# A change to a kernel

A Trainium2 kernel in Tile. Each change is traced through the code before it is run; then its result is given, and at the end why.

## The inputs

From the reference program:

~~~python
D_MODEL = 1024
BATCH = 1
SEQ = 128
DEPTH = 1
DEC_BATCH = 1
DEC_SEQ = 512
PAST_LEN = 128
GRID_W = 64
D_A = 512
NH_A = 4
DH_A = D_A // NH_A
CHUNK = 128
D_B = 512
CONV_W = 31
D_FF = 2816
FFN_CONV = 3
N_MOD = 6
SPLIT_SIZES = (D_A, D_A, D_A, D_A, NH_A, NH_A, NH_A, NH_A, 2 * D_B, D_MODEL, D_MODEL)
IN_COLS = 4 * D_A + 4 * NH_A + 2 * D_B + 2 * D_MODEL
FORGET_BIAS = 3.0
EPS = 1e-6
kernel_name = "hybrid_mlstm_conformer_dit_step"
_first_inputs = setup_inputs
_narrow_inputs = setup_inputs
~~~

The reference program's inputs, by name, type and shape:

~~~text
x_prompt: float32 [1, 128, 1024]
x_sample: float32 [1, 512, 1024]
c: float32 [1, 1024]
state_C: float32 [1, 1, 2, 4, 128, 128]
state_n: float32 [1, 1, 2, 4, 128]
state_m: float32 [1, 1, 2, 4]
c_ctx: float32 [1024]
w_ada: float32 [1, 1024, 6144]
b_ada: float32 [1, 6144]
norm1_g: float32 [1, 1024]
w_in: float32 [1, 1024, 5136]
b_in: float32 [1, 5136]
mlstm_norm_g: float32 [1, 512]
w_proj_a: float32 [1, 512, 1024]
conv_dw_w: float32 [1, 31, 512]
conv_dw_b: float32 [1, 512]
conv_ln_g: float32 [1, 512]
conv_ln_b: float32 [1, 512]
w_proj_b: float32 [1, 512, 1024]
w_out: float32 [1, 1024, 1024]
norm2_g: float32 [1, 1024]
w_up: float32 [1, 1024, 5632]
ffn_dw_w: float32 [1, 3, 3, 2816]
ffn_dw_b: float32 [1, 2816]
w_down: float32 [1, 2816, 1024]
final_norm_g: float32 [1024]
~~~

## The kernel

This version passes the check below. Parts that the changes do not touch are left out, as marked.

~~~python
from contextlib import ExitStack
import numpy as np
import concourse.bass as bass
import concourse.tile as tile
from concourse import mybir
from concourse._compat import with_exitstack
F32 = mybir.dt.float32
F32R = mybir.dt.float32r
BF16 = mybir.dt.bfloat16
AF = mybir.ActivationFunctionType
ALU = mybir.AluOpType
P = 128
D = 1024
KD = D // P
NCTX = 128
NLAT = 512
T = NCTX + NLAT
TH = T // 2
NH = 4
NCH = T // P
CONV_W = 31
PADW = 15
TF = 656
# ... lines 24 to 31 left out
QS = float(P) ** -0.5
# ... lines 33 to 35 left out
for _name, _w in [("c", 16), ("b_ada", 48), ("norm1_g", 8), ("b_q", 4), ("b_k", 4), ("b_o", 4), ("b_gi", 1),
# ... lines 37 to 40 left out
    _n += _w
NCOLS = _n
NSEL = 128 + 128 + 4 + 8 + 8
NMASK = 2 * 128
# ... lines 45 to 67 stand in the diff
        b += [("pb", k, m) for k in range(4)]
    for nm in ("woA", "woB"):
        b += [(nm, k, m) for m in range(8) for k in range(KD)]
    for nm in ("upA", "upB"):
        b += [(nm, k, m) for m in (0, NF, 1) for k in range(KD)]
    b += [("up", k, NF + 1) for k in range(KD)]
    for i, (fs, ks) in enumerate(zip(UPS, DNS)):
# ... lines 75 to 77 left out
        for nm, npre in (("dn", 2),) if i == 0 else (("dnA", 3), ("dnB", 0)):
            b += [(nm, f, m) for m in range(npre) for f in ks[:-1]]
            b += [(nm, ks[-1], m) for m in range(npre)]
            b += [(nm, f, m) for m in range(npre, 8) for f in ks]
    return b
BLOCKS = _blocks()
GB = 8
# ... lines 85 to 146 stand in the diff
    ctx: ExitStack,
    tc: tile.TileContext,
    xT: bass.AP,
    cols_d: bass.AP,
# ... lines 151 to 157 left out
    cst_d: bass.AP,
    yT: bass.AP,
    ocst: bass.AP,
    om: bass.AP,
# ... lines 162 to 170 stand in the diff
    wp = ctx.enter_context(tc.tile_pool(name="wp", bufs=3))
    sm = ctx.enter_context(tc.tile_pool(name="sm", bufs=2))
    pools = {}
    def psum_pools(nmm, nps):
        if pools:
            pools["stack"].close()
        pools["stack"] = st = ExitStack()
        pools["mm"] = st.enter_context(tc.tile_pool(name=f"mm{nmm}", bufs=nmm, space=bass.MemoryType.PSUM))
        pools["ps"] = st.enter_context(tc.tile_pool(name=f"ps{nps}", bufs=nps, space=bass.MemoryType.PSUM))
    psum_pools(2, 4)
    ctx.enter_context(tc.manual_schedule())
    first = ExitStack()
    adp = first.enter_context(tc.tile_pool(name="adp", bufs=6))
    def A(shape, dt=F32, name="a"):
        return ap.tile(shape, dt, tag="A", name=name)
    def small(shape, name):
        if shape[1] >= 64:
            return A(shape, name=name)
        return sm.tile(shape, F32, tag=name, name=name)
    def mm_ps():
        return pools["mm"].tile([P, 2, 512], F32, tag="mm", name="mm")
    def ps():
        return pools["ps"].tile([P, 512], F32, tag="ps", name="ps")
    def halves(t):
        return t[:, 0:T].rearrange("p (h n) -> p h n", h=2)
# ... lines 196 to 199 left out
    ident = sel[:, 0:128]
    adasel = sel[:, 128:256]
    sel8 = sel[:, 260:268]
    def col(name, i=0):
        a = _COLS[name][0] + i
        return cols[:, a:a + 1]
    def colr(name):
        a, b = _COLS[name]
        return cols[:, a:b]
    bidx = {b: i for i, b in enumerate(BLOCKS)}
    stage = {}
    ready = {}
# ... lines 212 to 226 left out
        ready[g] = (hi, lo)
    state = {"g": -1}
    def W(b, width=P):
# ... lines 230 to 237 left out
        hi, lo = ready[g]
        return hi[:, o * P:o * P + width], lo[:, o * P:o * P + width]
    def three(out, whl, xhl, first, last):
        (wh, wl), (xh, xl) = whl, xhl
        for o, s in out:
            PE.matmul(o, lhsT=wh, rhs=xh[:, s], start=first, stop=False)
        for o, s in out:
# ... lines 245 to 251 stand in the diff
        for i, k in enumerate(ks):
            three(outs, W((mat, k, m)), xs[i], first and i == 0, last and i == len(ks) - 1)
        return pt
    def split(src, name, hi=None, lo=None):
        hi = A([P, T], F32R, name + "h") if hi is None else hi
        lo = A([P, T], F32R, name + "l") if lo is None else lo
        S.activation(hi, src, AF.Copy)
        V.tensor_sub(lo, src, hi.bitcast(F32))
        return hi, lo
    ones32 = cp.tile([P, 32], F32, name="ones32")
    V.memset(ones32, 1.0)
    epsc = cp.tile([P, 1], F32, name="epsc")
    V.memset(epsc, EPS)
    bgrp = T // 4
    def colsum_into(pc, tile_, n, first, last):
# ... lines 267 to 273 stand in the diff
            pt = ps()
            for j in range(2):
                g = 2 * h + j
# ... lines 277 to 283 stand in the diff
        S.activation(y, src, AF.Sqrt, scale=scale, bias=epsc)
        v = small([P, w], name + "v")
        V.tensor_scalar(v, src, scale, EPS, op0=ALU.mult, op1=ALU.add)
        V.reciprocal(y, y)
        t = small([P, w], name + "t")
        V.tensor_mul(t, y, y)
        V.scalar_tensor_tensor(t, t, -0.5, v, op0=ALU.mult, op1=ALU.mult)
        V.scalar_tensor_tensor(y, t, 1.5, y, op0=ALU.add, op1=ALU.mult)
        return y
# ... lines 293 to 312 left out
    V.tensor_scalar(sc_pad[:, :, 0:2], th.rearrange("p (k c) -> p k c", c=2), 0.5, None, op0=ALU.mult)
    mods = cp.tile([P, 48, 2], F32, name="mods")
    sc1p = cp.tile([P, 8], F32, name="sc1p")
    V.tensor_scalar(sc1p, colr("b_ada")[:, 8:16], 1.0, None, op0=ALU.add)
    halfc = cp.tile([P, 40], F32, name="halfc")
    HC = {}
    o = 0
    for nm in ("b_ua", "b_ub", "b_o", "mlstm_g", "ln_g", "ln_b", "b_ga", "b_gb"):
        a, b = _COLS[nm]
# ... lines 322 to 329 stand in the diff
    ada1_load(2)
    load(1)
    sqrt_table()
    pc = ps()
    for j in range(KD):
        sq = A([P, T], name="sq")
        S.activation(sq, x[j], AF.Square)
        colsum_into(pc, sq, bgrp, j == 0, j == KD - 1)
    r1 = rstd(pc[:, 0:bgrp], bgrp, 1.0 / D, "rs")
# ... lines 339 to 346 left out
    hs = []
# ... lines 348 to 385 left out
    pu = [[t[:, h, 0:TH] for h in range(2)] for t in pu] + [[ps()[:, 0:TH] for h in range(2)]]
    for j in range(KD + 1):
        if j < KD:
            if j > 0:
                mrows.append(ada1(j))
                ada1_mods(j, mrows[j])
            first_h(j)
            if 0 < j < KD - 3:
                ada1_load(j + 3)
# ... lines 395 to 403 stand in the diff
            for h in range(2):
                S.activation(y[:, HALF[h]], pa[h], AF.Identity, scale=0.5, bias=hcol("b_ua", m))
        else:
            S.activation(halves(y), pa[:, :, 0:TH], AF.Identity, scale=0.5, bias=hcol("b_ua", m))
        return y
    def glu_b(m, y, pb):
        t = A([P, T], name="gt")
        if isinstance(pb, list):
            for h in range(2):
                S.activation(t[:, HALF[h]], pb[h], AF.Tanh, scale=0.5, bias=hcol("b_ub", m))
# ... lines 414 to 434 left out
    def add_conv(m, g):
        for j in [MID] + [j for j in range(CONV_W) if j != MID]:
            od.later("conv", lambda m=m, g=g, j=j: conv_tap(m, g, j), m % 2)
# ... lines 438 to 440 left out
    for m in range(1, 4):
        y = y1 if m == 1 else glu_a(m, mtile("u", m, range(KD), hs))
        pb = mtile("u", m + 4, range(KD), hs)
        add_conv(m, glu_b(m, y, pb))
    modp = cp.tile([P, 32, 2, 2], F32, name="modp")
    cb = []
# ... lines 447 to 455 stand in the diff
                cb.append(t)
    adq = {}
    def ada_load(n):
        if n < 64:
            t, i = divmod(n, 2)
            st = sp.tile([P, 512], F32, tag="ad", name="ad", bufs=2)
            Q.dma_start(st, ada2_d[t, :, 512 * i:512 * i + 512])
            adq[n] = st
    def ada_tile(n, c):
# ... lines 465 to 468 left out
        junk = sm.tile([P, 512], BF16, tag="junk", name="junk", bufs=1)
        V.scalar_tensor_tensor(junk, st, 1.0, cb[2 * c + i], op0=ALU.mult, op1=ALU.mult,
                               accum_out=modp[:, t, i, c:c + 1])
        if c == 1:
            adq.pop(n)
            ada_load(n + 2)
    def ada_done(a, b):
# ... lines 476 to 504 stand in the diff
    for k in range(KD):
        w = W(("v", k, 0), 512)
        for c in range(NCH):
            tok = slice(c * P, (c + 1) * P)
            three([(pv[c], slice(0, 512))], (hs[k][0][:, tok], hs[k][1][:, tok]), w, k == 0, k == KD - 1)
    for c in range(NCH):
        V.tensor_tensor(va[c][:, :, 0:P], pv[c].rearrange("p (a b) -> p a b", a=NH),
                        vb.rearrange("p (a b) -> p a b", a=NH), op=ALU.add)
    pg = mtile("g", 0, range(KD), hs)
    GR = 64
    FW, BW = slice(0, 4), slice(32, 36)
    ca = cp.tile([P, NCH, P], F32, name="ca")
    ej = cp.tile([P, NCH, GR], F32, name="ej")
    decb = cp.tile([P, 8, NCH], F32, name="decb")
    ones64 = cp.tile([GR, P], F32, name="ones64")
    V.memset(ones64, 1.0)
    MR = A([P, T], F32R, name="MR")
    IR = A([P, T], F32R, name="IR")
    def gates():
# ... lines 524 to 529 left out
        S.activation(az, az, AF.Exp, scale=-1.0)
        S.activation(az, az, AF.Ln, bias=1.0)
        V.tensor_sub(lf, lf, az)
        keep = A([GR, T], name="keep")
        G.memset(keep, 1.0)
        for c in range(NCH):
            G.memset(keep[FW, c * P:c * P + 1], 0.0)
            G.memset(keep[BW, c * P + P - 1:c * P + P], 0.0)
        bc = A([GR, T], name="bc")
        G.memset(bc, 0.0)
        dd = A([GR, T], name="dd")
        G.memset(dd, 0.0)
# ... lines 542 to 548 stand in the diff
        V.tensor_sub(arow, gi, bc)
        for c in range(2, NCH):
# ... lines 551 to 557 stand in the diff
        V.tensor_tensor_scan(M[BW, P - 1::-1], dd[BW, P - 1::-1], arow[BW, P - 1::-1], 0.0,
                             op0=ALU.add, op1=ALU.max)
        V.tensor_tensor_scan(M[BW, T - 1:P - 1:-1], dd[BW, T - 1:P - 1:-1], arow[BW, T - 1:P - 1:-1], m0[BW],
                             op0=ALU.add, op1=ALU.max)
        M3 = M.rearrange("p (c l) -> p c l", l=P)
        b3 = bc.rearrange("p (c l) -> p c l", l=P)
        mp = small([GR, NCH], "mp")
        ml = small([GR, NCH], "ml")
        bl = small([GR, NCH], "bl")
        G.memset(mp, 0.0)
        G.memset(ml, 0.0)
        G.memset(bl, 0.0)
# ... lines 570 to 572 left out
        me = small([GR, NCH], "me")
        V.tensor_add(me, ml, bl)
        V.tensor_copy(mp[FW, 1:2], m0[FW])
        V.tensor_copy(mp[FW, 2:NCH], me[FW, 1:NCH - 1])
# ... lines 577 to 583 stand in the diff
        V.tensor_add(mj, bc, M)
        inter = A([GR, T], name="inter")
        V.tensor_tensor(inter.rearrange("p (c l) -> p c l", l=P), mp[:, :].unsqueeze(2).to_broadcast([GR, NCH, P]),
                        M3, op=ALU.subtract)
        S.activation(inter, inter, AF.Exp)
        dec = small([GR, NCH], "dec")
        V.tensor_sub(dec, mp, ml)
        S.activation(dec, dec, AF.Exp)
        for src, dst in ((M, MR), (inter, IR)):
            V.tensor_copy(dst[0:GR, :], src)
            V.tensor_sub(dst[GR:P, :], src, dst[0:GR, :].bitcast(F32))
# ... lines 595 to 601 stand in the diff
            PE.transpose(pt[:, P:P + GR], mj[:, c * P:(c + 1) * P], ident[0:GR, 0:GR])
# ... lines 603 to 615 stand in the diff
    Q.dma_start(mk0, mask_d)
    maskb = cp.tile([P, 2, 4, P], BF16, name="maskb")
    for d in range(2):
        V.tensor_copy(maskb[:, d], mk0[:, d * P:(d + 1) * P].unsqueeze(1).to_broadcast([P, 4, P]))
    identb = cp.tile([P, P], BF16, name="identb")
# ... lines 621 to 773 stand in the diff
            for h in range(2):
                s = slice(2 * nz * h, 2 * nz * (h + 1))
# ... lines 776 to 785 stand in the diff
                s = slice(2 * nz * h, 2 * nz * (h + 1))
                V.tensor_mul(z[m][:, s], z[m][:, s], rb[h])
            V.tensor_scalar(z[m], z[m], hcol("ln_g", m), hcol("ln_b", m), op0=ALU.mult, op1=ALU.add)
            t = A([P, TF], name="zt")
            S.activation(t, z[m], AF.Tanh)
            y = A([P, T], name="zy")
            V.scalar_tensor_tensor(y[:, 0:NCTX], t[:, 0:NCTX], 1.0, z[m][:, 0:NCTX], op0=ALU.add, op1=ALU.mult)
# ... lines 793 to 827 stand in the diff
                tag = ("g1", "m2", "m2", "g2")[n // 16]
                for c in range(2):
                    od.later(tag, lambda n=n, c=c: ada_tile(n, c))
                for n1, a, b in ((15, 0, 8), (47, 8, 24), (63, 24, 32)):
                    if n == n1:
                        od.later(tag, lambda a=a, b=b: ada_done(a, b))
        sg = [sgt.pop(("ga", m)), sgt.pop(("gb", m))]
        for i, (nm, src) in enumerate((("pa", hA), ("pb", zs))):
# ... lines 836 to 842 stand in the diff
    PIECES = [[(0, 0, NCTX), (1, NCTX, TH)], [(1, TH, T)]]
    def mhalf(mat, m, ks, xs, h, pt=None, first=True, last=True):
        pt = mm_ps()[:, h, 0:TH] if pt is None else pt
        for i, k in enumerate(ks):
            three([(pt, HALF[h])], W((mat, k, m)), xs[i], first and i == 0, last and i == len(ks) - 1)
        return pt
    def residual(xj, pt, gate, h):
        for c, a, b in PIECES[h]:
            V.scalar_tensor_tensor(xj[:, a:b], pt[:, a - h * TH:b - h * TH], gate[:, c:c + 1], xj[:, a:b],
# ... lines 852 to 858 left out
    hgrp = TH // 4
    def norm_add(m, h, pc):
        sq = A([P, TH], name="sq2")
        S.activation(sq, x2[m][:, HALF[h]], AF.Square)
        pend.append((sq, pc, m))
    def norm_flush():
        while pend:
            sq, pc, m = pend.pop(0)
            colsum_into(pc, sq, hgrp, m == 0, m == 7)
    def bcast_half(r):
        pt = ps()
# ... lines 870 to 876 stand in the diff
    def norm2(h, pc):
        if h == 0:
            od.need("m2")
            V.tensor_scalar(a2, mods[:, 32:40, :], 1.0, None, op0=ALU.add)
            V.tensor_mul(a2, a2, colr("norm2_g").unsqueeze(2).to_broadcast([P, 8, 2]))
# ... lines 882 to 888 stand in the diff
            t = A([P, TH], name="h2")
            V.tensor_mul(t, x2[j][:, s], rb)
            for c, a, b in PIECES[h]:
                V.tensor_scalar(t[:, a - h * TH:b - h * TH], t[:, a - h * TH:b - h * TH], a2[:, j, c:c + 1],
# ... lines 893 to 899 stand in the diff
    t_n2 = []
    for h in range(2):
        pc2 = None
        for m in range(8):
            pt = mhalf(("woA", "woB")[h], m, range(KD), mg, h)
            if m == 0:
                pc2 = ps()
# ... lines 907 to 921 left out
    def ffn_gate(f, pgt):
# ... lines 923 to 926 left out
        acc = A([P, TF], name="acc")
# ... lines 928 to 956 left out
    for h in range(2):
        if h == 1:
            od.finish(t_n2[1])
        for pt, m in zip(pts, first3):
            mhalf(("upA", "upB")[h], m, range(KD), h2, h, pt=pt[:, h, 0:TH])
            if h == 1 and m == 0:
                ge0 = ffn_gate(0, pt)
            if h == 1 and m == NF:
                ffn_act(0, ge0, pt)
# ... lines 966 to 975 stand in the diff
        else:
            pt = mtile("dn", m, ks, [acts[f] for f in ks])
        for h in range(2):
            residual(x2[m], pt[:, h, 0:TH], g2c[:, m, :], h)
    for f in ks:
        acts.pop(f)
    for f in UPS[1]:
        ffn_tile(f)
# ... lines 984 to 997 stand in the diff
        npre = 3 if h == 0 else 0
        pts = [mhalf(mat, m, ks[:-1], [acts[f] for f in ks[:-1]], h, last=False) for m in range(npre)]
        for m in range(8):
            if m < npre:
                pt = mhalf(mat, m, ks[-1:], [acts[ks[-1]]], h, pt=pts[m], first=False)
            else:
                pt = mhalf(mat, m, ks, [acts[f] for f in ks], h)
            if m == 0:
                pc3 = ps()
# ... lines 1007 to 1017 left out
def _layout(inputs):
# ... lines 1019 to 1026 left out
    at = 0
    for nm, w in (("q", 512), ("k", 512), ("v", 512), ("o", 512), ("if", 4), ("ff", 4), ("ib", 4), ("fb", 4),
                  ("u", 1024), ("ga", 1024), ("gb", 1024)):
# ... lines 1030 to 1038 left out
    for nm in ("q", "k", "o", "ga", "gb"):
# ... lines 1040 to 1090 left out
    for nm, key in (("wo", "w_out"), ("up", "w_up"), ("dn", "w_down")):
# ... lines 1092 to 1095 left out
    for i, (nm, k, m) in enumerate(BLOCKS):
        w[i] = mats[nm][k * P:(k + 1) * P, m * P:(m + 1) * P]
    a["w"] = np.ascontiguousarray(np.transpose(w.reshape(NGRP, GB, P, P), (0, 2, 1, 3))).reshape(NGRP, P, GB * P)
    C = f["state_C"][0, 0].reshape(8, P, P)
# ... lines 1100 to 1104 left out
def kernel(**inputs):
# ... lines 1106 to 1109 left out
    arrays, args = {}, []
    for name in _INS:
        a = np.ascontiguousarray(lay[name])
        arrays[f"in_{name}"] = a
        args.append(nc.dram_tensor(f"in_{name}", a.shape, mybir.dt.from_np(a.dtype), kind="ExternalInput").ap())
    for name, shape in _OUTS:
        args.append(nc.dram_tensor(f"out_{name}", shape, F32, kind="ExternalOutput").ap())
# ... lines 1117 to 1120 left out
    cs = np.transpose(r["out_ocst"], (1, 0, 2)).reshape(1, 1, 2, NH, P, P + 1)
# ... lines 1122 to 1129 left out
~~~

## The check

Each version is built for the chip and then run in the instruction-level simulator with its race detector on. The run must end, and the outputs must be finite and agree with the reference within bounds. A version can fail by a data race, a semaphore race, a deadlock, NaN or inf, wrong values, a read of memory that it has not written, or a refusal by the build. The simulator fills memory that was never written with NaN and refuses most reads of bytes that still belong to an earlier tile. Tile gives a tile its slot at its first write; tiles of one tag take their slots in the order in which the code first writes them, while other ready work may be reordered; a deadlock over slots is found when the kernel is built. The race detector takes semaphore waits and drains, with what follows from them, as order. Queue order serves between TensorE's matmuls and transposes, except in the row-tile case below; on another engine it does not order a compute instruction's write after an earlier compute instruction's read, whatever the distance. It also counts as data races, when nothing orders them, two engines on one PSUM bank and 32-partition quadrant, reads included; two matmuls from different row tiles of one tiling mode into one bank and quadrant; and two Pool instructions in which different Q7 cores both read or both write the same 16 partitions, the cores being counted from each operand's start partition. A wait on an engine's compute instruction covers its earlier compute instructions. Most reads of SBUF or PSUM bytes last written under another tensor's name are refused, padding included.

## Change 1, to the kernel above

~~~diff
--- before.py
+++ after.py
@@ -45,23 +45,25 @@
 UPS = [list(range(0, NFH + 1)), list(range(NFH + 1, NF))]
 DNS = [list(range(0, NFH)), list(range(NFH, NF))]
 NPRE = 2
-NPOST = 2
-NA = 48
-NA2 = 10
+NA = 38
+NA2 = 18
+NB = 19
+NC2 = 11
+SLACK = 600.0
+KQ = [("k", 0), ("k", 1), ("q", 0), ("q", 1), ("k", 2), ("k", 3), ("q", 2), ("q", 3)]
 def _blocks():
     b = []
     for k in range(KD):
         b += [("u", k, 0), ("u", k, 4), ("u", k, 1)]
     for c in (5, 2, 6, 3, 7):
         b += [("u", k, c) for k in range(KD)]
-    b += [("k", k, m) for m in range(4) for k in range(KD)]
+    b += [(nm, k, m) for nm, m in KQ[:4] for k in range(KD)]
     b += [("v", k, m) for k in range(KD) for m in range(4)]
     b += [("g", k, 0) for k in range(KD)]
-    b += [("q", k, m) for m in range(4) for k in range(KD)]
-    b += [(nm, k, m) for m in range(NPRE) for nm in ("ga", "gb") for k in range(KD)]
+    b += [(nm, k, m) for nm, m in KQ[4:] for k in range(KD)]
     b += [("o", k, m) for m in range(4) for k in range(KD)]
     for m in range(8):
-        for mm in range(NPRE, NPRE + NPOST) if m == 0 else (m + NPRE + NPOST - 1,):
+        for mm in range(NPRE) if m == 0 else (m + NPRE - 1,):
             if mm < 8:
                 b += [(nm, k, mm) for nm in ("ga", "gb") for k in range(KD)]
         b += [("pa", k, m) for k in range(4)]
@@ -85,62 +87,109 @@
 NSTART = 2 * GB
 NGRP = -(-len(BLOCKS) // GB)
 class _Timed:
-    def __init__(self, eng, clock, key):
-        self._eng, self._clock, self._key = eng, clock, key
+    def __init__(self, eng, order, key):
+        self._eng, self._order, self._key = eng, order, key
     def __getattr__(self, name):
         fn = getattr(self._eng, name)
         def call(*args, **kw):
-            out = kw.get("out", args[0] if args else None)
-            n = 1
-            for d in out.shape[1:]:
-                n *= d
-            fast = name in ("tensor_scalar", "tensor_copy", "memset")
-            self._clock.add(self._key, (125 if name == "scalar_tensor_tensor" else 75) + n / (1.92 if fast else 0.96))
+            ops = [a for a in (*args, *kw.values()) if hasattr(a, "tensor")]
+            self._order.issue(self._key, name, ops, kw)
             return fn(*args, **kw)
         return call
 class _Order:
+    LAT = 150.0
     def __init__(self):
-        self.now = 0.0
         self.free = {}
+        self.ready = {}
         self.side = []
         self.bg = {}
-    def add(self, key, ns):
-        self.free[key] = max(self.free.get(key, 0.0), self.now) + ns
+        self.line = None
+    @property
+    def now(self):
+        return self.free.get("PE", 0.0)
+    @staticmethod
+    def _size(ap):
+        n = 1
+        for d in ap.shape[1:]:
+            n *= d
+        return n
+    def cost(self, key, name, ops, kw):
+        n = self._size(ops[0])
+        if key == "PE":
+            n = self._size(ops[2])
+            if ops[2].tensor.dtype == F32:
+                if kw.get("tile_position") is not None:
+                    return n / 2.4 + 10
+                return max(4 * n / 2.4, 213.0) if n >= P else 410.0
+            return n / 2.4 + 3 if n >= 256 or ops[2].tensor.dtype == BF16 else 213.0
+        if key == "S":
+            return 95 + n / 1.2 + (93 if "accum_out" in kw else 0)
+        if key == "V":
+            fast = name in ("tensor_scalar", "tensor_copy", "memset")
+            if name == "reciprocal":
+                return 70 + 6.2 * n
+            return (125 if name == "scalar_tensor_tensor" else 75) + n / (1.92 if fast else 0.96)
+        if key == "G":
+            return 70 + n * 1.1
+        return ops[0].shape[0] * n * 4 / 360.0
+    def issue(self, key, name, ops, kw):
+        out, ins = ops[0], ops[1:]
+        acc = kw.get("accum_out")
+        t = max([self.free.get(key, 0.0)] + [self.ready.get(a.tensor.name, 0.0) for a in ins if a is not acc])
+        if key == "Q":
+            t = max(t, self.now)
+        if key == "PE" and not kw.get("start", True):
+            pass
+        elif key in ("V", "S", "G"):
+            t = max(t, self.ready.get(out.tensor.name, 0.0) - self.LAT)
+        t += self.cost(key, name, ops, kw)
+        self.free[key] = t
+        done = t + (2000.0 if key == "Q" else self.LAT)
+        for a in (out,) if acc is None else (out, acc):
+            self.ready[a.tensor.name] = done
+        if self.line is not None and key != "PE":
+            self.line[0] = max(self.line[0], done)
     def spawn(self, gen):
-        t = [self.now, gen, False]
+        t = [0.0, gen, False]
         self.side.append(t)
         self._go(t)
         return t
     def _go(self, t):
+        outer, self.line = self.line, t
+        t[0] = self.now
         try:
-            t[0] = self.now + 1000.0 * (next(t[1]) or 0.0)
+            t[0] += 1000.0 * (next(t[1]) or 0.0)
         except StopIteration:
             t[2] = True
             self.side.remove(t)
-    def step(self, ns):
-        self.now += ns
+        self.line = outer
+    def step(self):
         for t in list(self.side):
             if not t[2] and t[0] <= self.now:
                 self._go(t)
-        while self.bg and self.free.get("V", 0.0) < self.now + 600.0:
+        while self.bg and self.free.get("V", 0.0) < self.now + SLACK:
             self.fill()
     def finish(self, *tasks):
         for t in tasks:
             while not t[2]:
-                self.now = max(self.now, t[0])
-                self.step(0.0)
-                if not t[2] and t[0] <= self.now:
-                    self._go(t)
+                first = min((s for s in self.side), key=lambda s: s[0])
+                self.free["PE"] = max(self.now, first[0])
+                self._go(first)
+                self.step()
     def later(self, tag, fn, lane=0):
         self.bg.setdefault(lane, []).append((tag, fn))
     def fill(self):
+        outer, self.line = self.line, None
         lane = next(iter(self.bg))
         work = self.bg.pop(lane)
         work.pop(0)[1]()
         if work:
             self.bg[lane] = work
+        self.line = outer
+    def waits(self, tag):
+        return any(t == tag for work in self.bg.values() for t, _ in work)
     def need(self, tag):
-        while any(t == tag for work in self.bg.values() for t, _ in work):
+        while self.waits(tag):
             self.fill()
 @with_exitstack
 def tile_trunk(
@@ -162,9 +211,8 @@
 ):
     nc = tc.nc
     od = _Order()
-    V = _Timed(nc.vector, od, "V")
-    S, G, PE = nc.scalar, nc.gpsimd, nc.tensor
-    Q = nc.sync
+    V, S, G, PE, Q = (_Timed(e, od, k) for e, k in ((nc.vector, "V"), (nc.scalar, "S"), (nc.gpsimd, "G"),
+                                                    (nc.tensor, "PE"), (nc.sync, "Q")))
     cp = ctx.enter_context(tc.tile_pool(name="cp", bufs=1))
     ap = ctx.enter_context(tc.tile_pool(name="ap", bufs=NA))
     sp = ctx.enter_context(tc.tile_pool(name="sp", bufs=3))
@@ -245,7 +293,7 @@
             PE.matmul(o, lhsT=wh, rhs=xl[:, s], start=False, stop=False)
         for o, s in out:
             PE.matmul(o, lhsT=wl, rhs=xh[:, s], start=False, stop=last)
-        od.step(3 * sum((s.stop - s.start) for _, s in out) / 2.4)
+        od.step()
     def mtile(mat, m, ks, xs, pt=None, first=True, last=True):
         pt = mm_ps() if pt is None else pt
         outs = [(pt[:, h, 0:TH], HALF[h]) for h in range(2)]
@@ -267,7 +315,6 @@
         for g in range(4):
             PE.matmul(pc[32 * g:32 * g + 32, 0:n], lhsT=ones32, rhs=tile_[:, g * n:(g + 1) * n],
                       start=first, stop=last, tile_position=(0, 32 * g))
-        od.now += n / 0.6
     def bcast(r, n):
         out = []
         for h in range(2):
@@ -277,7 +324,6 @@
                 PE.matmul(pt[:, j * n:(j + 1) * n], lhsT=sel[:, 256 + g:257 + g].to_broadcast([P, P]), rhs=r,
                           start=True, stop=True)
             out.append(pt[:, 0:2 * n])
-        od.now += 4 * n / 0.6
         return out
     def rstd(src, w, scale, name):
         y = small([P, w], name + "y")
@@ -322,8 +368,6 @@
         V.tensor_scalar(halfc[:, o:o + b - a], cols[:, a:b], 0.5, None, op0=ALU.mult)
         HC[nm] = o
         o += b - a
-    bqs = cp.tile([P, 4], F32, name="bqs")
-    V.tensor_scalar(bqs, colr("b_q"), QS, None, op0=ALU.mult)
     ada1_load(0)
     ada1_load(1)
     load(0)
@@ -395,9 +439,6 @@
         if j >= 1:
             u0_k(j - 1)
     first.close()
-    ap2 = ctx.enter_context(tc.tile_pool(name="ap2", bufs=NA2))
-    def A2(shape, dt=F32, name="b"):
-        return ap2.tile(shape, dt, tag="B", name=name)
     def glu_a(m, pa):
         y = A([P, T], name="gy")
         if isinstance(pa, list):
@@ -447,9 +488,9 @@
     def ada_cond():
         for c in range(2):
             for i in range(2):
-                t = A([P, 512], name="cb")
+                t = A2([P, 512], name="cb")
                 Q.dma_start(t, crow_d[c:c + 1, 512 * i:512 * i + 512].to_broadcast([P, 512]))
-                e = A([P, 512], name="cbt")
+                e = A2([P, 512], name="cbt")
                 S.activation(e, t, AF.Tanh, scale=0.5)
                 V.scalar_tensor_tensor(t, e, 1.0, t, op0=ALU.add, op1=ALU.mult)
                 V.tensor_scalar(t, t, 0.5, None, op0=ALU.mult)
@@ -476,29 +517,35 @@
         V.tensor_add(mods[:, 16 + a:16 + b, :], modp[:, a:b, 0, :], modp[:, a:b, 1, :])
         V.tensor_add(mods[:, 16 + a:16 + b, :], mods[:, 16 + a:16 + b, :],
                      colr("b_ada")[:, 16 + a:16 + b].unsqueeze(2).to_broadcast([P, b - a, 2]))
+    mid = ExitStack()
+    bp = mid.enter_context(tc.tile_pool(name="bp", bufs=NB))
+    cp2 = mid.enter_context(tc.tile_pool(name="cp2", bufs=NC2))
+    P1 = P + 1
+    def B(shape, name):
+        return bp.tile(shape, F32, tag="B", name=name)
+    def C2(shape, name):
+        return cp2.tile(shape, F32, tag="C", name=name)
     kT = []
-    ktm = []
-    def k_tokens():
-        for c in range(NCH):
-            pt = ps()
-            for h in range(NH):
-                PE.transpose(pt[:, h * P:(h + 1) * P], kT[h][:, c * P:(c + 1) * P], ident)
-            od.now += 870.0
-            t = A2([P, NH, P], name="ktm")
-            S.activation(t, pt.rearrange("p (h d) -> p h d", h=NH), AF.Copy)
-            ktm.append(t)
-            yield 2.0
-    for m in range(4):
-        pt = mtile("k", m, range(KD), hs)
-        t = A([P, T], name="k")
-        S.activation(halves(t), pt[:, :, 0:TH], AF.Identity, bias=col("b_k", m))
-        kT.append(t)
-    vb = A([P, 512], name="vb")
+    qT = []
+    bqs = cp.tile([P, 4], F32, name="bqs")
+    V.tensor_scalar(bqs, colr("b_q"), QS, None, op0=ALU.mult)
+    def kq_tile(nm, m):
+        pt = mtile(nm, m, range(KD), hs)
+        t = A([P, T], name=nm)
+        if nm == "k":
+            S.activation(halves(t), pt[:, :, 0:TH], AF.Identity, bias=col("b_k", m))
+            kT.append(t)
+        else:
+            S.activation(halves(t), pt[:, :, 0:TH], AF.Identity, scale=QS, bias=bqs[:, m:m + 1])
+            qT.append(t)
+    for nm, m in KQ[:4]:
+        kq_tile(nm, m)
+    vb = B([P, 512], "vb")
     Q.dma_start(vb, vbias_d.to_broadcast([P, 512]))
     va = []
     for c in range(NCH):
-        t = A2([P, NH, P + 1], name="v")
-        G.memset(t[:, :, P:P + 1], 1.0)
+        t = B([P, NH, P1], "v")
+        G.memset(t[:, :, P:P1], 1.0)
         va.append(t)
     pv = [mm_ps(), mm_ps()]
     pv = [pv[c // 2][:, c % 2, :] for c in range(4)] + [ps()]
@@ -542,7 +589,7 @@
         M = A([GR, T], name="M")
         G.memset(M, 0.0)
         pk1 = A([P, T], name="pk1")
-        yield 1.0
+        yield
         V.tensor_tensor_scan(bc[FW, :], keep[FW, :], lf[FW, :], 0.0, op0=ALU.mult, op1=ALU.add)
         V.tensor_tensor_scan(bc[BW, ::-1], keep[BW, ::-1], lf[BW, ::-1], 0.0, op0=ALU.mult, op1=ALU.add)
         arow = pk1[0:GR, :]
@@ -551,7 +598,7 @@
             V.tensor_copy(dd[FW, c * P:c * P + 1], bc[FW, c * P - 1:c * P])
         for c in range(1, NCH - 1):
             V.tensor_copy(dd[BW, c * P + P - 1:c * P + P], bc[BW, (c + 1) * P:(c + 1) * P + 1])
-        yield 1.0
+        yield
         m0 = col("m0")
         V.tensor_tensor_scan(M[FW, 0:P], dd[FW, 0:P], arow[FW, 0:P], 0.0, op0=ALU.add, op1=ALU.max)
         V.tensor_tensor_scan(M[FW, P:T], dd[FW, P:T], arow[FW, P:T], m0[FW], op0=ALU.add, op1=ALU.max)
@@ -577,7 +624,7 @@
         V.tensor_copy(mp[BW, NCH - 1:NCH], m0[BW])
         V.tensor_copy(mp[BW, 1:NCH - 1], me[BW, 2:NCH])
         Q.dma_start(om, me[:, 0:1])
-        yield 1.0
+        yield
         V.tensor_tensor(pk1[GR:P, :].rearrange("p (c l) -> p c l", l=P), arow.rearrange("p (c l) -> p c l", l=P),
                         ml[:, :].unsqueeze(2).to_broadcast([GR, NCH, P]), op=ALU.subtract)
         mj = A([GR, T], name="mj")
@@ -595,7 +642,7 @@
         dg = small([GR, 8, NCH], "dg")
         V.tensor_tensor(dg, sel8[0:GR, :].unsqueeze(2).to_broadcast([GR, 8, NCH]),
                         dec[:, :].unsqueeze(1).to_broadcast([GR, 8, NCH]), op=ALU.mult)
-        yield 8.0
+        yield
         for c in range(NCH):
             pt = ps()
             PE.transpose(pt[:, 0:P], pk1[:, c * P:(c + 1) * P], ident)
@@ -603,13 +650,10 @@
             V.tensor_copy(ca[:, c, 0:GR], pt[:, 0:GR])
             S.activation(ca[:, c, GR:P], pt[:, GR:P], AF.Exp)
             S.activation(ej[:, c, :], pt[:, P:P + GR], AF.Exp, scale=-1.0)
-            od.now += 600.0
-            yield 0.8
+            yield
         pt = ps()
         PE.matmul(pt[:, 0:8 * NCH], lhsT=ones64, rhs=dg.rearrange("p a b -> p (a b)"), start=True, stop=True)
         V.tensor_copy(decb.rearrange("p a b -> p (a b)"), pt[:, 0:8 * NCH])
-    t_gates = od.spawn(gates())
-    t_ktm = od.spawn(k_tokens())
     Ca = cp.tile([P, 8, P + 1], F32, name="Ca")
     Q.dma_start(Ca, cst_d)
     mk0 = A([P, NMASK], name="mk0")
@@ -621,153 +665,164 @@
     V.tensor_copy(identb, ident)
     selM = cp.tile([P, 8], F32R, name="selM")
     V.tensor_copy(selM, sel[:, 268:276])
-    qT = []
-    for m in range(4):
-        pt = mtile("q", m, range(KD), hs)
-        t = A([P, T], name="q")
-        S.activation(halves(t), pt[:, :, 0:TH], AF.Identity, scale=QS, bias=bqs[:, m:m + 1])
-        qT.append(t)
-    od.finish(t_gates, t_ktm)
     hf_ = {}
     hA = []
-    sgo = []
-    P1 = P + 1
+    sgo = {}
+    PR = {}
+    def setup(p):
+        hd = (2 * p, 2 * p + 1)
+        kq, E, qp = [], [], {}
+        for c in range(NCH):
+            tok = slice(c * P, (c + 1) * P)
+            pt = ps()
+            for i, h in enumerate(hd):
+                PE.transpose(pt[:, i * P:(i + 1) * P], kT[h][:, tok], ident)
+            for i, h in enumerate(hd):
+                PE.matmul(pt[:, (2 + i) * P:(3 + i) * P], lhsT=kT[h][:, tok], rhs=qT[h][:, tok],
+                          start=True, stop=True)
+            t = B([P, 2, 2, P], "kq")
+            S.activation(t, pt.rearrange("p (a h l) -> p a h l", a=2, h=2), AF.Copy)
+            kq.append(t)
+            E.append(B([P, 2, 2, P], "E"))
+            yield
+        pe = ps()
+        for d in range(2):
+            for i, h in enumerate(hd):
+                o = pe[:, (2 * d + i) * P:(2 * d + i + 1) * P]
+                PE.matmul(o, lhsT=identb, rhs=maskb[:, d, 0, :], start=True, stop=False)
+                PE.matmul(o, lhsT=selM[:, 4 * d + h:4 * d + h + 1].to_broadcast([P, P]), rhs=MR[:, 0:P],
+                          start=False, stop=True)
+        for d in range(2):
+            for i, h in enumerate(hd):
+                S.activation(E[0][:, d, i, :], pe[:, (2 * d + i) * P:(2 * d + i + 1) * P], AF.Exp, scale=-1.0,
+                             bias=ca[:, 0, 32 * d + h:32 * d + h + 1])
+        PR[p] = (kq, E, qp)
+        yield
+        for d in range(2):
+            for i, h in enumerate(hd):
+                lhs = selM[:, 4 * d + h:4 * d + h + 1].to_broadcast([P, P])
+                pe = ps()
+                PE.matmul(pe, lhsT=identb, rhs=maskb[:, d].rearrange("p a b -> p (a b)"), start=True, stop=False)
+                PE.matmul(pe, lhsT=lhs, rhs=MR[:, P:T], start=False, stop=True)
+                for c in range(1, NCH):
+                    S.activation(E[c][:, d, i, :], pe[:, (c - 1) * P:c * P], AF.Exp, scale=-1.0,
+                                 bias=ca[:, c, 32 * d + h:32 * d + h + 1])
+                pi = ps()
+                PE.matmul(pi, lhsT=lhs, rhs=IR[:, P:T], start=True, stop=True)
+                qq = B([P, NLAT], "qp")
+                V.tensor_mul(qq, qT[h][:, P:T], pi)
+                qp[d, i] = qq
+                yield
+    def scan(p, d):
+        kq, E, qp = PR[p]
+        hd = (2 * p, 2 * p + 1)
+        order = list(range(NCH)) if d == 0 else [0] + list(range(NCH - 1, 0, -1))
+        row = 32 * d
+        def pre(c, last):
+            V.tensor_mul(E[c][:, d], kq[c][:, 1], E[c][:, d])
+            if last:
+                return None
+            kw = C2([P, 2, P], "kw")
+            for i, h in enumerate(hd):
+                V.tensor_scalar(kw[:, i, :], kq[c][:, 0, i, :], ca[:, c, GR + row + h:GR + row + h + 1], None,
+                                op0=ALU.mult)
+            return kw
+        kw = pre(order[0], False)
+        for n, c in enumerate(order):
+            last = n == NCH - 1
+            yield
+            if not last:
+                pk = ps()
+                for i, h in enumerate(hd):
+                    PE.matmul(pk[:, i * P1:(i + 1) * P1], lhsT=kw[:, i, :], rhs=va[c][:, h, :], start=True, stop=True)
+            pn = ps()
+            for i, h in enumerate(hd):
+                o = pn[:, i * P1:(i + 1) * P1]
+                if c > 0:
+                    PE.matmul(o, lhsT=qp[d, i][:, (c - 1) * P:c * P], rhs=Ca[:, 4 * d + h, :], start=True, stop=False)
+                PE.matmul(o, lhsT=E[c][:, d, i, :], rhs=va[c][:, h, :], start=(c == 0), stop=True)
+            if c == 0:
+                cs = C2([P, 2, P1], "cs")
+                V.tensor_copy(cs, pk[:, 0:2 * P1].rearrange("p (a b) -> p a b", a=2))
+                Q.dma_start(ocst[:, 4 * d + 2 * p:4 * d + 2 * p + 2, :], cs)
+            elif not last:
+                for i, h in enumerate(hd):
+                    V.scalar_tensor_tensor(Ca[:, 4 * d + h, :], Ca[:, 4 * d + h, :], decb[:, 4 * d + h, c:c + 1],
+                                           pk[:, i * P1:(i + 1) * P1], op0=ALU.mult, op1=ALU.add)
+            rd = sm.tile([P, 2], F32, tag="rd", name="rd", bufs=4)
+            den = pn[:, 0:2 * P1].rearrange("p (a b) -> p a b", a=2)[:, :, P:P1]
+            S.activation(rd.unsqueeze(2), den, AF.Abs)
+            V.tensor_max(rd, rd, ej[:, c, row + 2 * p:row + 2 * p + 2])
+            V.reciprocal(rd, rd)
+            first = (p, c) not in hf_
+            if first:
+                hf_[p, c] = C2([P, 2, P], "hf")
+            for i in range(2):
+                num = pn[:, i * P1:i * P1 + P]
+                if first:
+                    S.activation(hf_[p, c][:, i, :], num, AF.Identity, scale=rd[:, i:i + 1])
+                else:
+                    V.scalar_tensor_tensor(hf_[p, c][:, i, :], num, rd[:, i:i + 1], hf_[p, c][:, i, :],
+                                           op0=ALU.mult, op1=ALU.add)
+            if not last:
+                kw = pre(order[n + 1], n + 1 == NCH - 1)
+    def head_out(p):
+        hd = (2 * p, 2 * p + 1)
+        hA.extend((A([P, T], F32R, "hAh"), A([P, T], F32R, "hAl")) for _ in hd)
+        sa = small([P, NCH, 2], "sa")
+        sq = C2([P, 2, P], "hsq")
+        for c in range(NCH):
+            for i in range(2):
+                S.activation(sq[:, i, :], hf_[p, c][:, i, :], AF.Square, accum_out=sa[:, c, i:i + 1])
+        r = rstd(sa.rearrange("p a b -> p (a b)"), 2 * NCH, 1.0 / P, "hr")
+        while any(h not in sgo for h in hd):
+            yield
+        for c in range(NCH):
+            hh = hf_.pop((p, c))
+            for i in range(2):
+                V.tensor_scalar(hh[:, i, :], hh[:, i, :], r[:, 2 * c + i:2 * c + i + 1], None, op0=ALU.mult)
+            yield
+            pt = ps()
+            for i in range(2):
+                PE.transpose(pt[:, i * P:(i + 1) * P], hh[:, i, :], ident)
+            tok = slice(c * P, (c + 1) * P)
+            t = C2([P, 2, P], "ha")
+            for i, h in enumerate(hd):
+                V.tensor_mul(t[:, i, :], pt[:, i * P:(i + 1) * P], sgo[h][:, tok])
+            for i, h in enumerate(hd):
+                S.activation(hA[h][0][:, tok], t[:, i, :], AF.Copy)
+            for i, h in enumerate(hd):
+                V.tensor_sub(hA[h][1][:, tok], t[:, i, :], hA[h][0][:, tok].bitcast(F32))
+            yield
     def mlstm():
-        QK = []
-        for c in range(NCH):
-            pq = ps()
-            for h in range(NH):
-                PE.matmul(pq[:, h * P:(h + 1) * P], lhsT=kT[h][:, c * P:(c + 1) * P],
-                          rhs=qT[h][:, c * P:(c + 1) * P], start=True, stop=True)
-            od.now += 870.0
-            t = A([P, NH, P], name="qk")
-            S.activation(t, pq.rearrange("p (h l) -> p h l", h=NH), AF.Copy)
-            QK.append(t)
-            yield 0.8
-        qps = []
-        for i in range(8):
-            pi = ps()
-            PE.matmul(pi, lhsT=selM[:, i:i + 1].to_broadcast([P, P]), rhs=IR[:, P:T], start=True, stop=True)
-            qq = A([P, NLAT], name="qp")
-            V.tensor_mul(qq, qT[i % 4][:, P:T], pi)
-            qps.append(qq)
-            od.now += 216.0
-            yield 0.8
-        for d in range(2):
-            qp = qps[4 * d:4 * d + 4]
-            E = []
-            for h in range(NH):
-                i = 4 * d + h
-                e = A([P, T], name="E")
-                lhs = selM[:, i:i + 1].to_broadcast([P, P])
-                for a, b in ((0, P), (P, T)):
-                    pe = ps()
-                    PE.matmul(pe[:, 0:b - a], lhsT=identb,
-                              rhs=maskb[:, d].rearrange("p a b -> p (a b)")[:, 0:b - a], start=True, stop=False)
-                    PE.matmul(pe[:, 0:b - a], lhsT=lhs, rhs=MR[:, a:b], start=False, stop=True)
-                    for c in range(a // P, b // P):
-                        S.activation(e[:, c * P:(c + 1) * P], pe[:, c * P - a:(c + 1) * P - a], AF.Exp, scale=-1.0,
-                                     bias=ca[:, c, 32 * d + h:32 * d + h + 1])
-                od.now += 700.0
-                E.append(e)
-                yield 1.2
-            order = list(range(NCH)) if d == 0 else [0] + list(range(NCH - 1, 0, -1))
-            row = 32 * d
-            def pre(c):
-                for h in range(NH):
-                    V.tensor_mul(E[h][:, c * P:(c + 1) * P], QK[c][:, h, :], E[h][:, c * P:(c + 1) * P])
-                kw = A([P, NH, P], name="kw")
-                for h in range(NH):
-                    V.tensor_scalar(kw[:, h, :], ktm[c][:, h, :], ca[:, c, GR + row + h:GR + row + h + 1], None,
-                                    op0=ALU.mult)
-                return kw
-            kw = pre(order[0])
-            yield 1.0
-            for n, c in enumerate(order):
-                last = n == NCH - 1
-                if not last:
-                    pk = [ps(), ps()]
-                    for h in range(NH):
-                        PE.matmul(pk[h // 2][:, (h % 2) * P1:(h % 2 + 1) * P1], lhsT=kw[:, h, :], rhs=va[c][:, h, :],
-                                  start=True, stop=True)
-                    od.now += 870.0
-                pn = [ps(), ps()]
-                for h in range(NH):
-                    o = pn[h // 2][:, (h % 2) * P1:(h % 2 + 1) * P1]
-                    if c > 0:
-                        PE.matmul(o, lhsT=qp[h][:, (c - 1) * P:c * P], rhs=Ca[:, 4 * d + h, :], start=True, stop=False)
-                    PE.matmul(o, lhsT=E[h][:, c * P:(c + 1) * P], rhs=va[c][:, h, :], start=(c == 0), stop=True)
-                od.now += 1300.0
-                yield 0.8
-                if c == 0:
-                    cs = A([P, NH, P1], name="cs")
-                    for i in range(2):
-                        V.tensor_copy(cs[:, 2 * i:2 * i + 2, :], pk[i][:, 0:2 * P1].rearrange("p (a b) -> p a b", a=2))
-                    Q.dma_start(ocst[:, 4 * d:4 * d + 4, :], cs)
-                elif not last:
-                    for h in range(NH):
-                        V.scalar_tensor_tensor(Ca[:, 4 * d + h, :], Ca[:, 4 * d + h, :],
-                                               decb[:, 4 * d + h, c:c + 1],
-                                               pk[h // 2][:, (h % 2) * P1:(h % 2 + 1) * P1],
-                                               op0=ALU.mult, op1=ALU.add)
-                rd = small([P, NH], "rd")
-                for i in range(2):
-                    den = pn[i][:, 0:2 * P1].rearrange("p (a b) -> p a b", a=2)[:, :, P:P1]
-                    S.activation(rd[:, 2 * i:2 * i + 2].unsqueeze(2), den, AF.Abs)
-                V.tensor_max(rd, rd, ej[:, c, row:row + NH])
-                V.reciprocal(rd, rd)
-                if d == 0:
-                    hf_[c] = A([P, NH, P], name="hf")
-                for h in range(NH):
-                    num = pn[h // 2][:, (h % 2) * P1:(h % 2) * P1 + P]
-                    if d == 0:
-                        S.activation(hf_[c][:, h, :], num, AF.Identity, scale=rd[:, h:h + 1])
-                    else:
-                        V.scalar_tensor_tensor(hf_[c][:, h, :], num, rd[:, h:h + 1], hf_[c][:, h, :],
-                                               op0=ALU.mult, op1=ALU.add)
-                if not last:
-                    kw = pre(order[n + 1])
-                yield 2.5
-    def head_out():
-        hA.extend((A([P, T], F32R, "hAh"), A([P, T], F32R, "hAl")) for _ in range(NH))
-        rs = []
-        for c in range(NCH):
-            hh = hf_[c]
-            ss = sm.tile([P, NH], F32, tag="ss", name="ss", bufs=NCH)
-            sq = A([P, NH, P], name="hsq")
-            for h in range(NH):
-                S.activation(sq[:, h, :], hh[:, h, :], AF.Square, accum_out=ss[:, h:h + 1])
-            rs.append(ss)
-        sa = small([P, NCH, NH], "sa")
-        for c in range(NCH):
-            V.tensor_copy(sa[:, c, :], rs[c])
-        r = rstd(sa.rearrange("p a b -> p (a b)"), NCH * NH, 1.0 / P, "hr")
-        yield 2.0
-        for c in range(NCH):
-            hh = hf_[c]
-            for h in range(NH):
-                V.tensor_scalar(hh[:, h, :], hh[:, h, :], r[:, NH * c + h:NH * c + h + 1], None, op0=ALU.mult)
-            yield 0.6
-            pt = ps()
-            for h in range(NH):
-                PE.transpose(pt[:, h * P:(h + 1) * P], hh[:, h, :], ident)
-            od.now += 870.0
-            tok = slice(c * P, (c + 1) * P)
-            for h in range(NH):
-                t = A([P, P], name="ha")
-                V.tensor_mul(t, pt[:, h * P:(h + 1) * P], sgo[h][:, tok])
-                S.activation(hA[h][0][:, tok], t, AF.Copy)
-                V.tensor_sub(hA[h][1][:, tok], t, hA[h][0][:, tok].bitcast(F32))
-            yield 0.8
+        while not t_gates[2]:
+            yield
+        for p in range(2):
+            while len(qT) < 2 * p + 2 or len(kT) < 2 * p + 2:
+                yield
+            t = od.spawn(setup(p))
+            while not t[2]:
+                yield
+            ts_ = [od.spawn(scan(p, d)) for d in range(2)]
+            while not all(t[2] for t in ts_):
+                yield
+            t_ho.append(od.spawn(head_out(p)))
+    t_ho = []
+    t_gates = od.spawn(gates())
+    t_ml = od.spawn(mlstm())
+    for nm, m in KQ[4:]:
+        kq_tile(nm, m)
     nz = TF // 4
     zs = []
     def conv_norm():
+        while od.waits("conv"):
+            yield
         pc = ps()
         for m in range(4):
             colsum_into(pc, z[m], nz, m == 0, m == 3)
         mu = small([P, nz], "mu")
         V.tensor_scalar(mu, pc[:, 0:nz], 1.0 / 512, None, op0=ALU.mult)
-        yield 0.8
+        yield
         mb = bcast(mu, nz)
         pc = ps()
         for m in range(4):
@@ -776,10 +831,10 @@
                 V.tensor_sub(z[m][:, s], z[m][:, s], mb[h])
             sq = A([P, TF], name="zsq")
             S.activation(sq, z[m], AF.Square)
-            yield 1.5
+            yield
             colsum_into(pc, sq, nz, m == 0, m == 3)
         rz = rstd(pc[:, 0:nz], nz, 1.0 / 512, "rs")
-        yield 3.0
+        yield
         rb = bcast(rz, nz)
         for m in range(4):
             for h in range(2):
@@ -793,35 +848,34 @@
             V.scalar_tensor_tensor(y[:, NCTX:T], t[:, NCTX + PADW:T + PADW], 1.0, z[m][:, NCTX + PADW:T + PADW],
                                    op0=ALU.add, op1=ALU.mult)
             zs.append(split(y, "z"))
-            yield 1.0
+            yield
     sgt = {}
     def gate_tile(nm, m):
         pt = mtile(nm, m, range(KD), hs)
         t = A([P, T], name=nm)
         S.activation(halves(t), pt[:, :, 0:TH], AF.Tanh, scale=0.5, bias=hcol("b_" + nm, m))
         sgt[nm, m] = t
-    t_ml = od.spawn(mlstm())
-    for m in range(NPRE):
-        for nm in ("ga", "gb"):
-            gate_tile(nm, m)
     for m in range(4):
         pt = mtile("o", m, range(KD), hs)
         t = A([P, T], name="sgo")
         S.activation(halves(t), pt[:, :, 0:TH], AF.Tanh, scale=0.5, bias=hcol("b_o", m))
         V.tensor_scalar(t, t, 1.0, hcol("mlstm_g", m), op0=ALU.add, op1=ALU.mult)
-        sgo.append(t)
-    od.finish(t_ml)
-    od.need("conv")
-    t_ho = od.spawn(head_out())
+        sgo[m] = t
     t_cn = od.spawn(conv_norm())
     mg = []
+    ap2 = None
+    def A2(shape, dt=F32, name="b"):
+        return ap2.tile(shape, dt, tag="B", name=name)
     for m in range(8):
-        for mm in range(NPRE, NPRE + NPOST) if m == 0 else (m + NPRE + NPOST - 1,):
+        for mm in range(NPRE) if m == 0 else (m + NPRE - 1,):
             if mm < 8:
                 gate_tile("ga", mm)
                 gate_tile("gb", mm)
         if m == 0:
-            od.finish(t_ho, t_cn)
+            od.finish(t_ml)
+            od.finish(t_cn, *t_ho)
+            mid.close()
+            ap2 = ctx.enter_context(tc.tile_pool(name="ap2", bufs=NA2))
             psum_pools(3, 2)
             ada_cond()
             for n in range(64):
@@ -836,7 +890,7 @@
             pt = mtile(nm, m, range(4), src)
             V.scalar_tensor_tensor(halves(sg[i]), halves(sg[i]), 1.0, pt[:, :, 0:TH], op0=ALU.add, op1=ALU.mult)
         V.tensor_add(sg[0], sg[0], sg[1])
-        if m < NA2 // 2:
+        if m < (NA2 - 4) // 2:
             mg.append(split(sg[0], "mg", A2([P, T], F32R, "mgh"), A2([P, T], F32R, "mgl")))
         else:
             mg.append(split(sg[0], "mg"))
@@ -870,7 +924,6 @@
         for g in range(4):
             PE.matmul(pt[:, g * hgrp:(g + 1) * hgrp], lhsT=sel[:, 256 + g:257 + g].to_broadcast([P, P]), rhs=r,
                       start=True, stop=True)
-        od.now += 4 * hgrp / 0.6
         return pt[:, 0:TH]
     a2 = cp.tile([P, 8, 2], F32, name="a2")
     h2 = []
@@ -882,7 +935,7 @@
             for j in range(KD):
                 h2.append((A([P, T], F32R, "h2h"), A([P, T], F32R, "h2l")))
         r2 = rstd(pc[:, 0:hgrp], hgrp, 1.0 / D, "rs")
-        yield 3.0
+        yield
         rb = bcast_half(r2)
         s = HALF[h]
         for j in range(KD):
@@ -893,7 +946,7 @@
                                 mods[:, 24 + j, c:c + 1], op0=ALU.mult, op1=ALU.add)
             S.activation(h2[j][0][:, s], t, AF.Copy)
             V.tensor_sub(h2[j][1][:, s], t, h2[j][0][:, s].bitcast(F32))
-            yield 0.5
+            yield
     od.need("g1")
     g1h = cp.tile([P, 8, 2], F32, name="g1h")
     V.tensor_scalar(g1h, mods[:, 16:24, :], 0.5, None, op0=ALU.mult)
@@ -966,10 +1019,11 @@
     ge1 = ffn_gate(1, pts[2])
     ffn_act(1, ge1, mtile("up", NF + 1, range(KD), h2))
     for f in UPS[0][2:]:
+        if f == (NA2 - 4) // 2:
+            od.need("g2")
         ffn_tile(f)
     ks = DNS[0]
     pts = [mtile("dn", m, ks[:-1], [acts[f] for f in ks[:-1]], last=False) for m in range(2)]
-    od.need("g2")
     for m in range(8):
         if m < 2:
             pt = mtile("dn", m, ks[-1:], [acts[ks[-1]]], pt=pts[m], first=False)
@@ -984,14 +1038,14 @@
     ks = DNS[1]
     def final(h, pc):
         r3 = rstd(pc[:, 0:hgrp], hgrp, 1.0 / D, "rs")
-        yield 3.0
+        yield
         rb = bcast_half(r3)
         s = HALF[h]
         for j in range(KD):
             V.scalar_tensor_tensor(x2[j][:, s], x2[j][:, s], col("final_g", j), rb, op0=ALU.mult, op1=ALU.mult)
             Q.dma_start(yT[j, :, s], x2[j][:, s])
             if h == 0:
-                yield 0.5
+                yield
     for h in range(2):
         mat = ("dnA", "dnB")[h]
         pc3 = None
~~~

### Trace

1. Hunks in order.
- Constants: `NA` 48→38, `NA2` 10→18, new `NB = 19`, `NC2 = 11`, `KQ`. `BLOCKS` is reordered for k, q, ga, gb.
- `_Timed`/`_Order`: new cost model. It changes only the emission interleaving. S, G, PE and Q are now wrapped too.
- `od.now +=` lines are removed. `bqs` and `ap2`/`A2` move later.
- `cb`, `cbt` move from tag A to `ap2`.
- New pools `bp` (tag B) and `cp2` (tag C) under `mid`. `vb` and `va` move to `bp`. `k_tokens` is removed.
- `gates`: bare yields, spawned later.
- mLSTM is split into `setup(p)`, `scan(p, d)` and `head_out(p)`, with PSUM tag `ps` (4 slots) and `rd` with `bufs=4`.
- `conv_norm` polls `od.waits("conv")`. `mid.close()` precedes the opening of `ap2`.
- `mg` threshold becomes 7. `od.need("g2")` moves.

2. Block order. `BLOCKS` gives u, k0 k1 q0 q1, v, g, k2 k3 q2 q3, o, then for m=0 ga/gb 0,1 and for m≥1 `m + 1`. The code consumes `KQ[:4]`, v, g, `KQ[4:]`, o, and then uses the same `range(NPRE) if m == 0` expression. At m=7, mm=8 is skipped, and `sgt.pop(("ga", m))` always finds an entry. The appends give `kT` k0..k3 and `qT` q0..q3 by head.

3. Wrappers. `cost` for PE reads `ops[2]`. Matmul gives out, lhsT, rhs and transpose gives out, in, ident, so three operands exist. `now` is now read-only, and every printed `od.now +=` is deleted. `finish` sets `free["PE"]` to `max(self.now, first[0])`, runs that earliest task and then calls `step`. `step` drains the conv work once now + 600 passes V's free time.

4. SBUF per partition. An A slot is `TF` = 656 × 4 = 2624 bytes, and an old `ap2` slot was 2560.
- Before: 48×2624 + 10×2560 = 151552.
- Middle phase: 38×2624 = 99712. B is `[P, NH, P1]` = 2064, padded 2080, ×19 = 39520. C is 1032, padded 1056, ×11 = 11616. Sum 150848.
- Late phase: 99712 + 18×2560 = 145792.
Both are below the old total. `rd` grows by two 32-byte slots.

5. B slots. p=0 holds va 5, kq 5, E 5, qp 4 = 19, plus `vb` = 20. `vb` is released after the `va` add, which depends on no later B tile, so the peak is 19. `setup(1)` is emitted only after both scans of p=0, so its 14 tiles take slots whose readers are already queued. The first-write order is kq0..4, E0, E1..4, qp.

6. C slots. There are 11. `head_out(0)` holds hf 5, plus `hsq` briefly and `ha` one at a time. It may wait on `sgo[0], sgo[1]` while `scan(1, d)` runs. The scans hold hf up to 5, kw one per direction, and cs. The worst case is 5+5 hf plus kw. Scan d0 visits 0,1,2,3,4 and scan d1 visits 0,4,3,2,1.
- After trip 1, hf holds {0,1,4}: 5+3+2 kw = 10.
- Trip 2 of d0: its kw is freed by the matmul, hf2 is added, then a new kw: 11.
- Trip 2 of d1 adds hf3 and then a kw: 12.
Is this reached? `sgo[0]` and `sgo[1]` exist after two o tiles. These follow the four `KQ[4:]` tiles, and `setup(1)` starts only after q3. `setup(1)` has 10 yields, each costing semaphore latency, against about 6.5 µs per mtile. By trip 2 of the scans, `head_out(0)` has therefore popped part of its hf tiles. An overflow is unlikely, but this rests on modelled times.

7. A slots, 38, with the gate tiles now later.
- mLSTM phase: hs 16, kT/qT 8, MR/IR 2, sgo 4, hA up to 8, and z 4 if tag A. x may also be tag A.
- At the end of p=0: 16 + 4 (k2,k3,q2,q3) + 2 + hA 4 + sgo + z.
- In the old code QK 5, qps 8, E 4–8, kw and hf 5 sat in A, about 24 tiles, and ga/gb 4 were live as well. These are now gone, against a loss of 10 slots.
- At m=0: hs 16, ga/gb 4, hA 8, zs 8 = 36. z, sgo and temporaries (`zt`, `zy`, `zsq`) drain as those fill.
- With sgo 2,3 still live while hA for p=1 is allocated: 16+4+8+2 = 30, plus conv_norm. At conv_norm's last m it holds zs 6, z 1, y and t, then two new split tiles, about 9–10. The sum is 39–40 if both peaks coincide.
- The old code had 8 gate tiles there, 4 more, in 48 slots. That suggests an old peak near 44 and a new one near 38–40.
The pools of x and z stand in left-out lines, so the total cannot be closed. The margin is thin.

8. PSUM `ps` with 4 slots and more concurrent tasks.
- `scan` takes pk and pn and emits all their readers within one segment, with no yield between.
- `setup` and `head_out` also consume each `ps()` before yielding.
- `gates` holds `pg`, an mm tile, which is read at its start.
- `conv_norm` holds `pc` across `yield`, and `mb` (2 tiles) until m=3's subtraction. It also holds a second `pc`, first written at the first `colsum_into`. That makes 3 slots held across yields, leaving 1.
- A concurrent `scan` trip needs pk and pn. pk is written, then pn's matmul waits for a slot. For c>0, pk's reader is the V `scalar_tensor_tensor` on `Ca`, emitted after pn's matmuls.
- pn's first matmul reads `Ca[:, 4 * d + h, :]`, and that V update overwrites it, so the update must wait for pn's matmul. pn's matmul waits for a slot that only pk's release, or later conv_norm work, can free.
- `rb` is similar but holds only 2 slots, which leaves enough.

9. Is the overlap in step 8 reached? `t_cn` is now spawned right after the o tiles, before `od.finish(t_ml)`. Previously it ran only beside `head_out`, which needs one slot at a time. p=1 starts after q3. Four o tiles give about 26 µs, and `setup(1)` has 10 segments followed by 5 scan trips per direction, so the scans plausibly run past the o tiles. The conv backlog is 124 taps of about 0.8 µs each, about 100 µs of V time, filled only while V is idle. It may end after the scans. If it ends during them, a trip with 0<n<4 can land in the two-yield window in which mb and the second pc are both held. Could Tile reorder conv_norm's later work ahead to free mb? The subtraction for m=3 depends on no ps slot, but `tc.manual_schedule()` is active and its handling is not printed.

10. New operands.
- In `setup`, transposes and `start=True` matmuls share one bank without accumulating.
- For `pe`, each group's start and stop pair completes before the next group starts. That fits the Trainium skill's "PSUM — Partial Sum Buffer" rule that a later first matmul clears bits and keeps data.
- `pn` groups are also sequential.
- `hf_[p, c]` is written by whichever direction comes first.
- `E[c][:, d]` is fully written in `setup` before `pre` reads it.
- `kw = None` is used only when `last` skips pk.
- `ocst` columns 4d+2p..+2 cover 0–7.

11. `ap2`: cb 4 plus mg 14 = 18, and `cbt` is transient before any mg. `od.need("g2")` at f=7 frees cb, probably for acts, whose lines are left out.

12. Weighing. No fault is certain. Data paths and shapes close. The remaining risks are slot cycles: ps in steps 8–9, tag A in step 7, and tag C in step 6. Each depends on the modelled interleaving. With three thin margins in a schedule-driven rewrite, a slot deadlock found at build is the leading forecast, narrowly ahead of a pass.

Verdict before the run: it deadlocks (chance of passing: 45 in 100).

### Result

The version passed the check.

## Why change 1 passed

A near version deadlocked:

~~~text
DeadlockException: Deadlock detected!
Tile cbt_3183 (needed by I-3184, InstActivation from kernel.py::97) is waiting for a slot of tag 'A' of pool 'ap' (bufs=38); all of that tag's slots are held by cb_3175, cb_3181, ga_2841, ga_2978, gb_2916, gb_3058, hAh_2058, hAh_2060, hAh_2552, hAh_2554, hAl_2059, hAl_2061, hAl_2553, hAl_2555, hh_239, hh_262, hh_319, hh_364, hh_415, hh_460, hh_501, hh_552, hl_240, hl_263, hl_320, hl_365, hl_416, hl_461, hl_502, hl_553, zh_3122, zh_3134, zh_3146, zh_3158, zl_3123, zl_3135, zl_3147, zl_3159.
If the tiles on a line above must be live at the same time, raise bufs= for their tag or give some of them another tag.
[cut]
~~~

From that version to this one:

~~~diff
--- before.py
+++ after.py
@@ -489,7 +489,7 @@
         for c in range(2):
             for i in range(2):
-                t = A([P, 512], name="cb")
+                t = A2([P, 512], name="cb")
                 Q.dma_start(t, crow_d[c:c + 1, 512 * i:512 * i + 512].to_broadcast([P, 512]))
-                e = A([P, 512], name="cbt")
+                e = A2([P, 512], name="cbt")
                 S.activation(e, t, AF.Tanh, scale=0.5)
                 V.scalar_tensor_tensor(t, e, 1.0, t, op0=ALU.add, op1=ALU.mult)
@@ -891,5 +891,5 @@
             V.scalar_tensor_tensor(halves(sg[i]), halves(sg[i]), 1.0, pt[:, :, 0:TH], op0=ALU.add, op1=ALU.mult)
         V.tensor_add(sg[0], sg[0], sg[1])
-        if m < NA2 // 2:
+        if m < (NA2 - 4) // 2:
             mg.append(split(sg[0], "mg", A2([P, T], F32R, "mgh"), A2([P, T], F32R, "mgl")))
         else:
@@ -1020,8 +1020,9 @@
     ffn_act(1, ge1, mtile("up", NF + 1, range(KD), h2))
     for f in UPS[0][2:]:
+        if f == (NA2 - 4) // 2:
+            od.need("g2")
         ffn_tile(f)
     ks = DNS[0]
     pts = [mtile("dn", m, ks[:-1], [acts[f] for f in ks[:-1]], last=False) for m in range(2)]
-    od.need("g2")
     for m in range(8):
         if m < 2:
~~~

The place that the message names is tag A of pool `ap`, cut from `NA = 48` to `NA = 38`. Tile's rule, stated in the message, is that a tile waits for a slot of its tag, and the build deadlocks when the holders cannot be released.

At `m == 0`, after `od.finish(t_cn, *t_ho)`, A holds `hs` 16, `hA` 8, `zs` 8 and ga/gb 4, which is 36. These tiles are read again only after `ada_cond()`. In the near version `ada_cond` drew from A. The message lists those 36 plus `cb_3175` and `cb_3181`, 38 in all, while `cbt_3183` waits. The first `cbt` used slot 38 and was released, the second `cb` took it, and the second `cbt` needed a 39th. That deadlock was found while building, so no program existed. In the original kernel the same `A(...)` lines were protected by `NA = 48`.

This version has `t = A2([P, 512], name="cb")` and `e = A2([P, 512], name="cbt")`, drawn from the freshly opened `ap2`, which has 18 empty slots. The four `cb` tiles stay live, so `if m < (NA2 - 4) // 2` limits `mg` to 7 pairs: 4 + 14 = 18. The old threshold with all eight `m` in `ap2` would need 20 (not run). The pass settles nothing about the chip.

The trace in hindsight. Step 12 went wrong: "a slot deadlock found at build is the leading forecast". It rested on three coincidences, none shown to occur.

Step 7 counted the 36 correctly but never joined them to the `cb`/`cbt` move, which step 11 checked only from the `ap2` side. Adding `ada_cond` to the 36 would have shown a certain overflow closed by the `A2` lines. The "39–40" assumed that the peaks of `head_out(1)` and `conv_norm` coincide. "The pools of x and z stand in left-out lines" is true; the message adds only that neither x nor z held an A slot at `ada_cond()` in the near version.

Step 8's "`conv_norm` holds `pc` across `yield`" is false for the first `pc`, whose only reader, the `tensor_scalar` into `mu`, is emitted before the yield; the count of 3 stands as `mb` 2 plus the second `pc`.

The `ps` overlap of steps 8–9 is new in this change, since the original spawned `conv_norm` after `od.finish(t_ml)`. It and step 6's overflow depend on the modelled interleaving, and the build deadlocked on neither.

To carry over. When a change lowers `bufs` for a shared tag, count the tiles that the code keeps live at each fixed join such as `od.finish(...)`, add what is allocated directly afterwards, and check which allocations the diff moved to another pool. A slot cycle that needs two unshown peaks to coincide ranks below such a count.
